# A change to a kernel

A Trainium2 kernel in raw Bass. Each change is traced through the code before it is run; then its result is given, and at the end why.

## The inputs

From the reference program:

~~~python
D_MODEL = 1024
BATCH = 1
SEQ = 1024
DEPTH = 1
DEC_BATCH = 8
DEC_SEQ = 4
PAST_LEN = 1024
PAGE_SIZE = 128
PLE_DIM = 256
GROUP_W = D_MODEL // 4
CONV_W = 3
POOL_WINDOWS = (2, 4, 8, 16)
POOL_GW = GROUP_W // len(POOL_WINDOWS)
POOL_BUF = max(POOL_WINDOWS) - 1
DSA_HEADS = 4
DSA_HD = GROUP_W // DSA_HEADS
IDX_HEADS = 8
IDX_HD = 64
IDX_SCALE = IDX_HEADS ** -0.5 * IDX_HD ** -0.5
TOPK_MAX = 256
DIFF_HEADS = 4
DIFF_VD = GROUP_W // DIFF_HEADS
DIFF_QD = DIFF_VD // 2
D_FF = 2816
Q_BLOCK = 128
EPS = 1e-6
SPLIT_SIZES = (GROUP_W, GROUP_W, GROUP_W,
               GROUP_W,
               DSA_HEADS * DSA_HD, DSA_HD, DSA_HD,
               IDX_HEADS * IDX_HD, IDX_HEADS, IDX_HD,
               DIFF_HEADS * 2 * DIFF_QD, DIFF_HEADS * 2 * DIFF_QD, DIFF_HEADS * DIFF_VD)
D_IN = sum(SPLIT_SIZES)
kernel_name = 'hymba_style_hybrid_decode_step'
~~~

The reference program's inputs, by name, type and shape:

~~~text
x_prompt: float32 [1, 1024, 1024]
x_sample: float32 [8, 4, 1024]
state_conv_a: float32 [1, 8, 2, 256]
state_pool: float32 [1, 8, 15, 256]
state_ffn: float32 [1, 8, 2, 2816]
cache_c_k: float32 [80, 1, 128, 64]
cache_c_v: float32 [80, 1, 128, 64]
cache_c_idx: float32 [80, 1, 128, 64]
cache_d_k: float32 [80, 1, 128, 4, 64]
cache_d_v: float32 [80, 1, 128, 4, 64]
page_table: int32 [8, 8]
p_prompt: float32 [1, 1, 1024, 256]
p_sample: float32 [1, 8, 4, 256]
norm_mix: float32 [1, 1024]
w_in: float32 [1, 1024, 2760]
conv_a: float32 [1, 3, 256]
pool_maps: float32 [1, 4, 64, 64]
pool_scale: float32 [1, 256]
diff_lambda: float32 [1, 4, 32]
diff_subln: float32 [1, 64]
w_out: float32 [1, 1024, 1024]
norm_ffn: float32 [1, 1024]
w_gate: float32 [1, 1024, 2816]
w_up: float32 [1, 1024, 2816]
conv_ffn: float32 [1, 3, 2816]
w_down: float32 [1, 2816, 1024]
norm_ple: float32 [1, 1024]
w_ple_gate: float32 [1, 1024, 1024]
w_ple: float32 [1, 256, 1024]
norm_final: float32 [1024]
~~~

## The kernel

This version passes the check below. Parts that the changes do not touch are left out, as marked.

~~~python
import math
from contextlib import ExitStack
import numpy as np
import concourse.bass as bass
from concourse import mybir
P = 128
D = 1024
KC = D // P
SEQ, DB, DT = 1024, 8, 4
NS = DB * DT
NT = SEQ + NS
QT = SEQ // P
# ... lines 13 to 33 left out
PROJ = ([(name, c) for c in range(2) for name in ("gc", "gh", "gb")] + [("ka", 0)] + [("qi", j) for j in range(4)]
        + [("cv", 0), ("dv", 0), ("dv", 1), ("pv", 0), ("pv", 1), ("dk", 0), ("dk", 1), ("dq", 0), ("dq", 1), ("cq", 0), ("cq", 1)])
NZ = len(PROJ)
# ... lines 37 to 50 left out
W_OUT = NZ
# ... lines 52 to 76 left out
QUANTA = [("pa", n, 0, 24, n) for n in range(NZ)]
ORDER = list(range(NZ))
for b in range(NZ):
# ... lines 80 to 100 left out
NFIRST = len(ORDER)
# ... lines 102 to 134 left out
        place = 4 * (u // 2) + u % 2
    else:
        v = u - NU_A
        place = 4 * (IDX_STEP + v // 6) + (0, 0, 1, 1, 2, 3)[v % 6]
# ... lines 139 to 145 left out
    for place, w in places:
# ... lines 147 to 150 left out
N_PB, N_OUT = 2 * NZ * 24, KC * 24
# ... lines 152 to 169 left out
for n in range(NZ):
# ... lines 171 to 173 left out
FREE_AT, HI_AT, LO_AT, CONV_AT, TANH_AT, MUL_AT, AH_AT, AL_AT = ({} for _ in range(8))
# ... lines 175 to 177 left out
for n in range(NZ, NQ):
# ... lines 179 to 191 left out
for s in range(NZ + 2, NFIRST):
    first = limit(FIRST_Q[s])
    at = put(HI_AT, min(DONE[LAST_Q[s - 3]] + 2, first), s)
    put(LO_AT, min(at + 1, first), s)
# ... lines 196 to 244 left out
for n in range(NN):
# ... lines 246 to 249 left out
    USES += MISC_AT.get(n, [])
# ... lines 251 to 254 left out
def build(nc, d):
# ... lines 256 to 258 left out
    with ExitStack() as ctx:
        def sb(name, shape, dt=f32):
            return ctx.enter_context(nc.sbuf_tensor(name, shape, dt))
        def sem(name):
            return ctx.enter_context(nc.semaphore(name))
# ... lines 264 to 267 left out
        AT_W = AT_Z + NZS * NT
# ... lines 269 to 284 left out
        wr = at("wr", [P, 3, KC, P], AT_W)
        wl = at("wl", [P, 3, KC, P], AT_W, f32r)
        wh = at("wh", [P, 3, KC, P], AT_W + 3 * KC * P, f32r)
# ... lines 288 to 341 left out
        spill = nc.dram_tensor("score_spill", (P, SC_N), f32, kind="Internal").ap()
        def c_(name, rows=P):
            at, n = CONST[name]
            return cst[0:rows, at:at + n]
        def early_(name, rows=P):
            at, n = EARLY[name]
            return early[0:rows, at:at + n]
        def p_(name):
            at, n = PARAM[name]
            return par[:, at:at + n]
        def bank(j):
            return ps8[:, j]
        def flat(u, rows=slice(0, P)):
            return ps8[rows, 2 * (u % 2):2 * (u % 2) + 2].rearrange("p a b -> p (a b)")
        samples = lambda a: a[:, SEQ:NT].rearrange("p (b t) -> p b t", t=DT)
        part_a, part_b = slice(0, NA), slice(NA, NT)
        class Chain:
            def __init__(self, eng, name):
                self.eng, self.sem, self.n, self.offset = eng, sem(name), 0, 0
            def link(self, ins):
                self.n += 1
                ins.then_inc(self.sem, 1)
                self.eng.wait_ge(self.sem, self.offset + self.n)
            def enter(self, passes, links):
                self.start, self.passes, self.links = self.n, passes, links
            def pass_of(self, j):
                self.offset = self.links * j
            def leave(self):
                assert self.n == self.start + self.links
                self.n, self.offset = self.start + self.passes * self.links, 0
            def mark(self, ins):
                self.n += 1
                ins.then_inc(self.sem, 1)
                return self.n
            def until(self, mark):
                self.eng.wait_ge(self.sem, mark)
        s_const, s_early, pt_in = sem("constants_loaded"), sem("early_constants"), sem("page_table_loaded")
        outs_stored = sem("outputs_stored")
# ... lines 380 to 386 stand in the diff
        def split_hi(act, slot, load_no):
            act.wait_ge(w_raw[slot], 16 * load_no)
            nc.scalar.activation(wh[:, slot], wr[:, slot], ACT.Copy).then_inc(w_hi, 1)
        def hi_of(act, s):
            split_hi(act, s % 3, s // 3 + 1)
        def split_lo(dve, s, slot):
            dve.wait_ge(w_hi, s + 1)
            nc.vector.tensor_tensor(wl[:, slot], wr[:, slot], wh[:, slot].bitcast(f32), ALU.subtract).then_inc(w_lo, 1)
        def lo_of(dve, s):
            split_lo(dve, s, s % 3)
        def load_block(sp, block, slot):
            src = d["weights"][block] if type(block) is int else d["weights"][bass.ds(block, 1)].rearrange("o p k m -> p (o k) m")
            sp.dma_start(wr[:, slot], src).then_inc(w_raw[slot], 16)
        def three(t, w_at, x_at, k):
            return ((wh, wl, wh)[t])[:, w_at, k], (x_at[0], x_at[0], x_at[1])[t]
        class Norm:
            def __init__(self, signals, turn, src, gain, rows, sums, factors, split=None):
                self.turn, self.signals = turn, signals
                self.src, self.gain, self.rows, self.sums, self.factors = src, p_(gain), rows, sums, factors
                self.split = split
                self.width = factors.shape[-1]
                self.full, self.rest = self.width // P, self.width % P
                self.sq, self.sum, self.stat, self.std, self.diag, self.bcast, self.xn, self.hi, self.lo, self.rec = signals
            def until(self, eng, signal, value):
                each = {self.sq: KC, self.sum: KC - 1, self.xn: KC, self.hi: KC, self.lo: KC}.get(signal, 1)
                eng.wait_ge(signal, self.turn * each + value)
            def tiles(self):
                return [(t, P if t < self.full else self.rest) for t in range(self.full + (self.rest > 0))]
            def square(self, act, k):
                if k >= 3:
                    self.until(act, self.sum, k - 2)
                nc.scalar.activation(self.rows[0 if k == 0 else 1 + k % 2], self.src(k), ACT.Square).then_inc(self.sq, 1)
            def add(self, dve, k):
                self.until(dve, self.sq, k + 1)
                if k > 1:
                    self.until(dve, self.sum, k - 1)
                nc.vector.tensor_tensor(self.rows[0], self.rows[0], self.rows[1 + k % 2], ALU.add).then_inc(self.sum, 1)
            def pe_sums(self, pe):
# ... lines 425 to 468 left out
            def dve_lo(self, dve, k):
                self.until(dve, self.hi, k + 1)
                nc.vector.tensor_tensor(self.split[1][:, k], self.rows[1 + k % 2], self.split[0][:, k].bitcast(f32),
                                        ALU.subtract).then_inc(self.lo, 1)
# ... lines 473 to 498 left out
        k_in, dk_in, dv_in = sem("idx_pages"), sem("diff_keys"), sem("diff_values")
        c_in = [sem("dsa_pages0"), sem("dsa_pages1")]
        zeroed, copied, wsel_set = sem("sample_zeroed"), sem("sample_copied"), sem("wsel_set")
        qis_copied = sem("idx_samples_copied")
        sidx_mm, sidx_relu, sscore_mm, sscored = sem("sidx_product"), sem("sidx_relu"), sem("sscore_product"), sem("sample_scored")
        dsq, drstd, dy = sem("dhead_squares"), sem("dhead_rstd"), sem("dhead_out")
        sc_saved, ssc_saved = (sem("scores_saved"), 16 * len(TILES)), (sem("sample_scores_saved"), 16)
        sc_back, ssc_back = (sem("scores_back"), 16 * len(TILES)), (sem("sample_scores_back"), 16)
        y_hi_a, y_lo_a, x_again_a, h_out_a = sem("mixer_hi_a"), sem("mixer_lo_a"), sem("x_again_a"), sem("residual_mixed_a")
        ag_cp, ag_conv, ag_tanh, a_mul = sem("gate_copied_a"), sem("gate_convolved_a"), sem("gate_tanh_a"), sem("gate_times_up_a")
        a_hi, a_lo, h_ffn_a = sem("mlp_hi_a"), sem("mlp_lo_a"), sem("residual_mlp_a")
        def real(n):
            return sum(item[0] != "none" for item in ITEMS[:max(n, 0)])
        def maps_of(n):
            return {"none": 0, "dsa": 1}.get(ITEMS[n][0], 2)
        def unit(n, m=0):
            return sum(maps_of(a) for a in range(n)) + m
        def tile_no(n):
            return sum(item[0] in PROMPT for item in ITEMS[:n]) // 4
        def diff_tiles(n):
            return sum(item[0] == "diff" for item in ITEMS[:n]) // 4
        def in_a(n):
            return n < A_END
        def logits(n, m=0):
            return (Pb_a if in_a(n) else Pb_b)[:, 2 if m else n % 2]
        def probs_t(n):
            return (PT_a if in_a(n) else PT_b)[:, n % 2]
        def causal(i):
            return CM[:, SEQ - (i + 1) * P:SEQ]
        def sample_mask(i):
            return SC[:, SC_AT[i]:SC_AT[i] + (i + 1) * P] if i in TILES else SC_a[:, :]
        SCALE = {"diff": DIFF_SCALE, "sdiff": DIFF_SCALE, "dsa": DSA_SCALE, "sdsa": DSA_SCALE}
        LAST_A_UNIT = unit(A_END)
        def freed(n):
            kind, f, c = QUANTA[n][:3]
            return {"pa": (evac, f + 1), "pb": (evac, NZ + 2 * f + c + 1), "out": (h_out_a, f + 1), "g": (ag_cp, f + 1),
                    "u": (a_mul, f + 1), "d": (h_ffn_a, KC * f + c + 1)}[kind]
        def pe_quantum(pe, n, j):
# ... lines 537 to 543 stand in the diff
                    pe.wait_ge(y_lo_a, KC)
                    pe.wait_ge(x_again_a, 16 * KC)
                if (kind, f) == ("g", 0):
                    pe.wait_ge(h_out_a, KC)
                    norm_ffn_a.until(pe, norm_ffn_a.lo, KC)
                if kind == "d":
                    pe.wait_ge(a_lo, 2 * f + 2)
            k, t = j // 3, j % 3
            if kind == "d":
                cols = slice(0, NA)
                w, x = three(t, s % 3, (ah_a[:, (2 * f + k) % 3], al_a[:, (2 * f + k) % 3]), 4 * k + c % 4)
            elif kind == "pb":
                cols = slice(0, CB)
                w, x = three(t, s % 3, (xh_b[:, k, c * CB:(c + 1) * CB], xl_b[:, k, c * CB:(c + 1) * CB]), k)
            else:
                cols = slice(0, NA)
                w, x = three(t, s % 3, (xh_a[:, k], xl_a[:, k]), k)
            last = nc.tensor.matmul(out[:, cols], w, x, start=j == 0, stop=j == count - 1)
            if j == count - 1:
                last.then_inc(dense_mm, 1)
        def pe_first_projection(pe):
            for n in range(NZ):
                for j in range(24):
                    if n == 0 and j % 3 == 0:
                        norm_a.until(pe, norm_a.lo, j // 3 + 1)
                    pe_quantum(pe, n, j)
                if n == 7:
                    norm_b.pe_sums(pe)
                if n == 9:
                    norm_b.pe_bcast(pe)
            norm_b.until(pe, norm_b.lo, KC)
        def pe_dense(pe, place):
            for a in issue(place):
                pe_quantum(pe, *MM[a])
        def z_of(name, j):
            return {"gc": (Z, GC), "gh": (Z, GH), "gb": (H, GB), "qi": (Z, QI), "cv": (Z, CV), "dv": (Z, DV), "pv": (H, PV),
                    "dk": (Z, DK), "dq": (H, DQ), "cq": (H, CQ)}[name], j
        def act_evacuate(act, n):
# ... lines 582 to 597 left out
        def act_first_projection(act):
            for n in range(NZ + 1):
                if n:
                    act_evacuate(act, n - 1)
                if 3 <= n + 2 < NZ + 2:
# ... lines 603 to 611 left out
        def act_dense(act, place):
            for n in FREE_AT.get(place, ()):
# ... lines 614 to 621 left out
            for f in TANH_AT.get(place, ()):
                act.wait_ge(ag_conv, f + 1)
                nc.scalar.activation(ge_a[:, f % 2, 0:NA], gv_a[:, f % 2, 0:NA], ACT.Tanh).then_inc(ag_tanh, 1)
            for f in AH_AT.get(place, ()):
# ... lines 626 to 628 left out
                nc.scalar.activation(ah_a[:, f % 3], gv_a[:, f % 2, 0:NA], ACT.Copy).then_inc(a_hi, 1)
            for s in HI_AT.get(place, ()):
                hi_of(act, s)
        def dve_first_projection(dve, link):
            for n in range(NZ + 1):
                if 3 <= n + 2 < NZ + 2:
                    lo_of(dve, n + 2)
                if n < 4:
                    for k in (2 * n, 2 * n + 1):
                        if k:
                            norm_b.add(dve, k)
                if n == 9:
                    norm_b.dve_diag(dve)
                if 10 <= n < 18:
                    norm_b.dve_split(dve, n - 10, n - 9)
                if n in (3, 6):
                    dve_conv(dve, link, n // 3 - 1, False)
                if n in (16, 17):
                    dve_pool(dve, link, n - 16, False)
        def dve_dense(dve, link, place):
            for n in FREE_AT.get(place, ()):
                kind, f, c = QUANTA[n][:3]
                if kind == "out":
                    dve.wait_ge(dense_mm, n + 1)
                    nc.vector.tensor_tensor(H[:, f, part_a], H[:, f, part_a], bank(6 + n % 2)[:, 0:NA], ALU.add).then_inc(h_out_a, 1)
                if kind == "d":
                    dve.wait_ge(dense_mm, n + 1)
                    if f:
                        dve.wait_ge(h_ffn_a, KC * (f - 1) + c + 1)
                    nc.vector.tensor_tensor(H[:, c, part_a], H[:, c, part_a], bank(6 + n % 2)[:, 0:NA], ALU.add).then_inc(h_ffn_a, 1)
            for f in CONV_AT.get(place, ()):
                dve_gate_conv(dve, link, f)
            for f in MUL_AT.get(place, ()):
                v, n = gv_a[:, f % 2, 0:NA], Q_OF["u", f, 0]
                dve.wait_ge(ag_tanh, f + 1)
                link(nc.vector.scalar_tensor_tensor(v, ge_a[:, f % 2, 0:NA], 1.0, v, ALU.add, ALU.mult))
                dve.wait_ge(dense_mm, n + 1)
                nc.vector.tensor_tensor(v, v, bank(6 + n % 2)[:, 0:NA], ALU.mult).then_inc(a_mul, 1)
# ... lines 667 to 674 stand in the diff
                dve.wait_ge(a_lo, f - 1)
            nc.vector.memset(e[:, 0:2], 0.0)
            link(nc.vector.tensor_scalar(w, p_("conv_ffn")[:, 3 * f:3 * f + 3], 0.5, None, ALU.mult))
            dve.wait_ge(ag_cp, f + 1)
            nc.vector.tensor_copy(gtail[:, f], e[:, NA:NA + 2])
            link(nc.vector.tensor_scalar(v, e[:, 0:NA], w[:, 0:1], None, ALU.mult))
            link(nc.vector.scalar_tensor_tensor(v, e[:, 1:NA + 1], w[:, 1:2], v, ALU.mult, ALU.add))
            nc.vector.scalar_tensor_tensor(v, e[:, 2:NA + 2], w[:, 2:3], v, ALU.mult, ALU.add).then_inc(ag_conv, 1)
        scratch = TN_b[:, :, :].rearrange("p a t -> p (a t)")
        def dve_conv(dve, link, c, second):
            cols, w = (part_b, NBP) if second else (part_a, NA)
            first = cols.start
            dve.wait_ge(evac, NZ + 2 * PROJ.index(("gb", c)) + 2 if second else PROJ.index(("gb", c)) + 1)
            n = 2 + w + (DB * 6 if second else 0)
            off = 0 if second else 3 * NA
            buf = at_scratch(off, 2 * n)
            U, T = buf[:, 0:n], buf[:, n:2 * n]
            k = p_("conv_a")[:, 3 * c:3 * c + 3]
            tok = lambda a: samples(a)
            if second:
                Us, Ts = (a[:, 2 + w:n].rearrange("p (b t) -> p b t", t=6) for a in (U, T))
                dve.wait_ge(s_early, 16)
                nc.vector.tensor_copy(U[:, 0:2], utail[:, c])
                nc.vector.tensor_copy(Us[:, :, 0:2], early_("st_conv").rearrange("p (c b t) -> p c b t", c=2, t=2)[:, c])
                nc.vector.tensor_tensor(Us[:, :, 2:6], tok(Z[:, GC + c]), tok(Z[:, GH + c]), ALU.mult)
            else:
                nc.vector.memset(U[:, 0:2], 0.0)
            link(nc.vector.tensor_tensor(U[:, 2:2 + w], Z[:, GC + c, first:first + w], Z[:, GH + c, first:first + w], ALU.mult))
            if not second:
                nc.vector.tensor_copy(utail[:, c], U[:, w:w + 2])
            link(nc.vector.tensor_scalar(T[:, 0:n - 2], U[:, 0:n - 2], k[:, 0:1], None, ALU.mult))
            link(nc.vector.scalar_tensor_tensor(T[:, 0:n - 2], U[:, 1:n - 1], k[:, 1:2], T[:, 0:n - 2], ALU.mult, ALU.add))
            link(nc.vector.scalar_tensor_tensor(T[:, 0:n - 2], U[:, 2:n], k[:, 2:3], T[:, 0:n - 2], ALU.mult, ALU.add))
            if second:
                nc.vector.tensor_tensor(tok(H[:, GB + c]), tok(H[:, GB + c]), Ts[:, :, 0:DT], ALU.mult)
                nc.vector.tensor_copy(ST[:, c, 0, 0:2], U[:, w:w + 2])
                nc.vector.tensor_copy(ST[:, c, 1:1 + DB, 0:2], Us[:, :, 4:6])
            nc.vector.tensor_tensor(H[:, GB + c, first:first + w], H[:, GB + c, first:first + w], T[:, 0:w], ALU.mult).then_inc(conv_done, 1)
# ... lines 713 to 715 left out
        def dve_pool(dve, link, c, second):
            cols, w = (part_b, NBP) if second else (part_a, NA)
            first = cols.start
            dve.wait_ge(evac, NZ + 2 * PROJ.index(("pv", c)) + 2 if second else PROJ.index(("pv", c)) + 1)
# ... lines 720 to 739 left out
            def finish(half, sums, win):
# ... lines 741 to 743 left out
                if not second:
                    table = c_("inv_cnt")[r, 16 * c:16 * c + 16]
                    link(nc.vector.tensor_tensor(small[r, 0:16], sums[r, off:off + 16], table, ALU.mult))
                    link(nc.vector.tensor_tensor(small[r, 0:16], small[r, 0:16], x[r, 0:16], ALU.subtract))
                last = nc.vector.scalar_tensor_tensor(x[r], sums[r, off:off + w], inv, x[r], ALU.mult, ALU.subtract)
                if second:
                    link(last)
                    return nc.vector.scalar_tensor_tensor(tok[r], s_of(sums)[r, :, off:off + DT], inv, tok[r], ALU.mult, ALU.subtract)
# ... lines 752 to 769 left out
        def pe_misc(pe, use):
            pe_use(pe, use)
            kind = use[0]
            if kind == "v":
                t = use[1]
                w, cols = (P, slice(t * P, t * P + P)) if t < QT else (NS, slice(SEQ, NT))
                pe.wait_ge(evac, NZ if t < TA else NZ + 2 * PROJ.index(("dv", 1)) + 2)
# ... lines 777 to 815 left out
        def pe_idx_unit(pe, u):
            i, a, w, p = UNITS[u]
            if u == 0:
                pe.wait_ge(evac, NZ)
            if u == NU_A:
                pe.wait_ge(evac, 3 * NZ)
# ... lines 822 to 863 left out
        def act_idx_samples(act):
            act.wait_ge(evac, NZ + 2 * PROJ.index(("qi", 3)) + 2)
# ... lines 866 to 907 left out
        class Top:
# ... lines 909 to 980 left out
            def ties(self, dve, link, js, first, final):
# ... lines 982 to 988 left out
                if final:
                    link(nc.vector.tensor_tensor(self.col(KK), self.col(KK), self.col(CNT), ALU.subtract))
# ... lines 991 to 1015 left out
        def dve_stage(dve, link, n, p):
            s = A_STAGE_AT.get((n, p))
# ... lines 1018 to 1027 left out
            s = B_STAGE_AT.get((n, p))
# ... lines 1029 to 1042 left out
        def act_stage(act, n, p):
            s = B_STAGE_AT.get((n, p))
            if type(s) is int:
                top_b.act_step(act, s, act_junk)
        def dve_lambda(dve, link):
# ... lines 1048 to 1054 left out
            link(nc.vector.tensor_tensor(small[:, 32:33], lamw[:, 3:4], lamw[:, 2:3], ALU.subtract))
# ... lines 1056 to 1166 left out
        def pe_mixers(pe, place):
            n, p = divmod(place, 4)
            for u in UNITS_AT.get(place, ()):
# ... lines 1170 to 1184 left out
            if p == 2:
                for use in MISC_AT.get(n, ()):
# ... lines 1187 to 1261 left out
        def dve_mix_a(dve):
            for k in range(KC):
                dve.wait_ge(y_hi_a, k + 1)
                nc.vector.tensor_tensor(xl_a[:, k], H[:, k, part_a], xh_a[:, k].bitcast(f32), ALU.subtract).then_inc(y_lo_a, 1)
# ... lines 1266 to 1268 left out
        def act_mixers(act, place):
            n, p = divmod(place, 4)
            for u in UNITS_AT.get(place, ()):
# ... lines 1272 to 1284 left out
            if p == 2:
                for use in MISC_AT.get(n, ()):
# ... lines 1287 to 1408 left out
        def dve_mixers(dve, chain, place):
            link = chain.link
            n, p = divmod(place, 4)
            for u in UNITS_AT.get(place, ()):
# ... lines 1413 to 1447 left out
                norm_ffn_a.dve_diag(dve)
            if place in (4 * B_FIRST + 3, 4 * B_FIRST + 4):
                k = 4 * (place - 4 * B_FIRST - 3)
                norm_ffn_a.dve_split(dve, k, k + 4)
        STORES = [("c_k", Z[0:HD, KC2], "ka", 0), ("c_idx", Z[0:HD, KI2], "ka", 0), ("c_v", Z[0:HD, CV], "cv", 0)]
        STORES += [("d_v", Z[:, DV + j], "dv", j) for j in range(2)] + [("d_k", Z[:, DK + j], "dk", j) for j in range(2)]
        LAST_UNIT_AT = {max(p for p, us in UNITS_AT.items() if TILE_UNITS[i] - 1 in us): j for j, i in enumerate(TILES)}
        SEARCHED_AT = [4 * n + p for (n, p), s in B_STAGE_AT.items() if s == ("mask", NTOP - 1)][0]
        def pool_spill(pool, j):
            at, S, rows = arrays_b[j]
            pool.dma_start(spill[0:rows, at:at + S], SC[0:rows, at:at + S]).then_inc((sc_saved if j < NTOP - 1 else ssc_saved)[0], 16)
        def pool_mixers(pool, place):
            n, p = divmod(place, 4)
            if p == 0 and ends_tile(n - 3) and ITEMS[n - 3][0] == "diff":
                pool.wait_ge(ss_ready, diff_tiles(n - 3) + 1)
                nc.gpsimd.tensor_tensor(rs4[:, 16:20], rs4[:, 12:16], neghalf[:, 0:4], ALU.pow).then_inc(head_rstd, 1)
            for name, src, block_name, j in STORES:
                if place == pos_after(block_name, j) + 1:
                    pool.wait_ge(evac, NZ + 2 * PROJ.index((block_name, j)) + 2)
                    pool.dma_start(d[name][j] if name[0] == "d" else d[name], src).then_inc(outs_stored, 16)
            if place == 4 * MIX_STEP + 2:
                for k in range(KC):
                    pool.wait_ge(y_lo_a, k + 1)
                    pool.dma_start(H[:, k, part_a], d["xT"][k, :, part_a]).then_inc(x_again_a, 16)
            if place in LAST_UNIT_AT:
                j = LAST_UNIT_AT[place]
                pool.wait_ge(idx_acc, TILE_UNITS[TILES[j]])
                pool_spill(pool, j)
            if place == 4 * SIDX_STEP + 3:
                pool.wait_ge(sscored, 1)
                pool_spill(pool, NTOP - 1)
                pool.dma_start(d["st_mix"], ST[:, :, :, :]).then_inc(mix_stored, 16)
            if place == 4 * B_FIRST:
                norm_ffn_a.pool(pool)
            if place == SEARCHED_AT:
                pool.wait_ge(top_b.searched, 1)
                for j in (NTOP - 1, *range(NTOP - 1)):
                    at, S, rows = arrays_b[j]
# ... lines 1486 to 1491 stand in the diff
            return src.rearrange("o p c -> p (o c)")
        def sp_idx_page(sp, b, g):
            if (b, g) == (0, 0):
                sp.wait_ge(pt_in, 16)
                sp.wait_ge(dense_mm, 3 * NZ)
            r = slice(HD * (b % 2), HD * (b % 2) + HD)
            page = page_no(sp, b * NPG + g)
            sp.dma_start(kring[r, b // 2, g], one(d["c_pages"][bass.ds(page, 1), HD:P, 0:P])).then_inc(k_in, 16)
        def sp_diff_keys(sp, b, g):
            if (b, g) == (0, 0):
                sp.wait_ge(sidx_mm, 1)
                sp.wait_ge(idx_mm, NU)
            elif g == 0:
                sp.wait_ge(qk_mm, unit(SDIFF[b - 1]) + 1)
            page = page_no(sp, b * NPG + g)
            sp.dma_start(pages[:, g * 512:g * 512 + 256], one(d["d_pages"][bass.ds(page, 1), :, 0:256])).then_inc(dk_in, 16)
        def sp_diff_values(sp, b, g):
            if g == 0 and b:
                sp.wait_ge(pv_mm, real(SDIFF[b - 1]) + 1)
            page = page_no(sp, b * NPG + g)
            sp.dma_start(pages[:, g * 512 + 256:g * 512 + 512], one(d["d_pages"][bass.ds(page, 1), :, 256:512])).then_inc(dv_in, 16)
        def sp_dsa_page(sp, j, b, g):
            if (b, g) == (0, 0):
                sp.wait_ge(pv_mm, real(SDIFF[DB - 1] if j < 2 else SDSA[j - 2]) + 1)
            r = slice(HD * b, HD * b + HD)
            page = page_no(sp, (2 * j + b) * NPG + g)
            sp.dma_start(dsa_keys(j)[r, g * P:(g + 1) * P], one(d["c_pages"][bass.ds(page, 1), 0:HD, 0:P])).then_inc(c_in[j % 2], 16)
            sp.dma_start(dsa_values(j, b)[:, g], one(d["c_pages"][bass.ds(page, 1), :, P:P + HD])).then_inc(c_in[j % 2], 16)
        def sp_second_part(sp):
            at = {}
            for s in range(NZ + 3, NFIRST):
                at.setdefault(max(DONE[LAST_Q[s - 3]], 0), []).append(s)
            for place in range(NPOS):
                if place == 0:
                    sp.wait_ge(dense_mm, NZ)
                    sp.dma_start(early[:, :], d["early"]).then_inc(s_early, 16)
                for b, g in IDX_PAGES_AT.get(place, ()):
                    sp_idx_page(sp, b, g)
                for b, g in KEYS_AT.get(place, ()):
                    sp_diff_keys(sp, b, g)
                for b, g in VALUES_AT.get(place, ()):
                    sp_diff_values(sp, b, g)
                for j, b, g in DSA_PAGES_AT.get(place, ()):
                    sp_dsa_page(sp, j, b, g)
                for s in at.get(place, ()):
                    sp.wait_ge(dense_mm, LAST_Q[s - 3] + 1)
                    load_block(sp, ORDER[s], s % 3)
        OB, FB = NFIRST, NFIRST + KC
        PL, PG = FB + 3 * FC, FB + 3 * FC + 2
        NLOADS = PG + KC
        BLOCK_OFF = W_OUT - OB
        y_hi_b, y_lo_b = sem("mixer_hi_b"), sem("mixer_lo_b")
        x_again_b = [sem(f"x_again_b{k}") for k in range(2)]
        h_out = sem("residual_mixed_b")
        st_loaded, st_stored, mix_stored = sem("ffn_state_loaded"), sem("ffn_state_stored"), sem("mixer_state_stored")
        w_conv, g_cp, g_conv, g_silu = sem("conv_weights_copied"), sem("gate_copied"), sem("gate_convolved"), sem("gate_silu")
        act_mul, b_hi, b_lo = sem("gate_times_up"), sem("mlp_hi"), sem("mlp_lo")
        d_mm, h_ffn = sem("down_product"), sem("residual_mlp")
        p_in, p_hi, p_lo = sem("ple_loaded"), sem("ple_hi"), sem("ple_lo")
        ple_mm, ple_cp = sem("ple_product"), sem("ple_copied")
        s_gate, h_ple = sem("ple_gate"), sem("residual_ple")
        y_rows = [sem("y_row0"), sem("y_row1")]
        def product_b(pe, first_bank, slot, ready=None):
            order = [(k, c) for k in range(KC) for c in range(2)] if ready else [(k, c) for c in range(2) for k in range(KC)]
            for k, c in order:
                if ready and c == 0:
                    ready(k)
                cols = slice(c * CB, (c + 1) * CB)
                for t in range(3):
                    w, x = three(t, slot, (xh_b[:, k, cols], xl_b[:, k, cols]), k)
                    last = nc.tensor.matmul(bank(first_bank + c)[:, 0:CB], w, x, start=k == 0 and t == 0, stop=k == KC - 1 and t == 2)
            return last
        def act_mix_b(act):
            act.wait_ge(dy, 2)
            act.wait_ge(use_cp, len(USES))
            act.wait_ge(dense_mm, NQ)
            for k in range(KC):
                nc.scalar.activation(xh_b[:, k], H[:, k, part_b], ACT.Copy).then_inc(y_hi_b, 1)
        def dve_mix_b(dve):
            for k in range(KC):
                dve.wait_ge(y_hi_b, k + 1)
# ... lines 1573 to 1579 stand in the diff
        def act_out(act):
            for m in range(KC):
                act.wait_ge(w_used, m + 1)
                hi_of(act, OB + m + 2)
                if m:
                    act.wait_ge(h_out, m)
                    norm_ffn_b.square(act, m - 1)
            act.wait_ge(h_out, KC)
            norm_ffn_b.square(act, KC - 1)
        def two_chunks(a):
            return a.rearrange("p (c t) -> p c t", c=2)
        def dve_out(dve):
            for m in range(KC):
                dve.wait_ge(w_used, m + 1)
                dve.wait_ge(x_again_b[m // 4], 64)
                h = two_chunks(H[:, m, part_b])
                nc.vector.tensor_tensor(h, h, ps8[:, 4 * (m % 2):4 * (m % 2) + 2, 0:CB], ALU.add).then_inc(h_out, 1)
                lo_of(dve, OB + m + 2)
                if m >= 2:
                    norm_ffn_b.add(dve, m - 1)
            norm_ffn_b.add(dve, KC - 1)
        def gate_block(g, q, s):
            return FB + 2 * q + (0 if s == 0 else 6 * g - 2)
        def gate_slot(q, s):
            return (FB + 2 * q + (0 if s == 0 else 4)) % 3
        def gate_load(g, q, s, ahead):
            n = FB + 2 * q + ahead + (0 if s == 0 else 4)
            return n // 3 + 1 if s == 0 else n // 3 + 1 + 2 * (g - 1)
        def down_block(g, s):
            return FB + 6 * g + (8 if s < GROUPS - 1 else 4)
        def down_slot(s):
            return (FB + (8 if s < GROUPS - 1 else 4)) % 3
        def gates_used(g, q):
            return KC + 4 * g + 2 * q + 1
        def down_bank(v):
            return bank((2, 3, 6, 7)[v % 4])[:, 0:CB]
        def chunk(a, f):
            return a[:, bass.ds(f, 1)].rearrange("p o x y -> p (o x) y")
        def pe_gate_up(pe, g, s):
# ... lines 1619 to 1629 stand in the diff
        V = 2 * KC
        def pe_down(pe, g, s):
# ... lines 1632 to 1638 stand in the diff
                    if s or v >= 4:
                        pe.wait_ge(h_ffn, g * V + v - 3)
                    for q in range(2):
                        cols = slice(c * CB, (c + 1) * CB)
                        for t in range(3):
                            w, x = three(t, slot, (ah_b[:, s % 2, q, cols], al_b[:, s % 2, q, cols]), 4 * q + m % 4)
                            last = nc.tensor.matmul(down_bank(v), w, x, start=q == 0 and t == 0, stop=q == 1 and t == 2)
                    last.then_inc(d_mm, 1)
        REST = CB - NS
        def act_gate_up(act, g, s):
            for q in range(2):
                f, slot = 2 * g + q, gate_slot(q, s)
                act.wait_ge(w_used, gates_used(g, q))
                split_hi(act, (slot + 2) % 3, gate_load(g, q, s, 2))
                if s:
                    act.wait_ge(g_conv, f - 1)
                e = ge_b[:, q]
                nc.scalar.activation(e[:, 2:2 + CB], bank(0)[:, 0:CB], ACT.Copy)
                nc.scalar.activation(e[:, 2 + CB:2 + NBP], bank(1)[:, 0:REST], ACT.Copy)
                nc.scalar.activation(e[:, 2 + NBP:].rearrange("p (b t) -> p b t", t=6)[:, :, 2:6],
                                     bank(1)[:, REST:CB].rearrange("p (b t) -> p b t", t=DT), ACT.Copy).then_inc(g_cp, 1)
                act.wait_ge(g_conv, f + 1)
                nc.scalar.activation(gv_b[:, q, 0:EXT - 2], gv_b[:, q, 0:EXT - 2], ACT.Silu).then_inc(g_silu, 1)
                act.wait_ge(w_used, gates_used(g, q) + 1)
                split_hi(act, slot, gate_load(g, q, s, 3))
                act.wait_ge(act_mul, f + 1)
                if s >= 2:
                    act.wait_ge(d_mm, (g - 1) * V)
                nc.scalar.activation(ah_b[:, s % 2, q], gu_b[:, q], ACT.Copy).then_inc(b_hi, 1)
        def act_down(act, g, s):
            slot = down_slot(s)
            base = FB + (8 if s < GROUPS - 1 else 4)
            for half in range(2):
                act.wait_ge(d_mm, g * V + KC * (half + 1))
                split_hi(act, (slot + half + 2) % 3, (base + half + 2) // 3 + 1 + 2 * g)
        def dve_gate_up(dve, chain, g, s):
            link = chain.link
            for q in range(2):
# ... lines 1677 to 1702 left out
        def dve_rest(dve, g, q, s):
            dve.wait_ge(b_hi, 2 * g + q + 1)
            nc.vector.tensor_tensor(al_b[:, s % 2, q], gu_b[:, q], ah_b[:, s % 2, q].bitcast(f32), ALU.subtract).then_inc(b_lo, 1)
        def dve_down(dve, g, s):
            for m in range(KC):
                if m == 1 and s + 1 < GROUPS:
                    split_lo(dve, down_block(g, s) + 1, (down_slot(s) + 1) % 3)
# ... lines 1710 to 1718 left out
                if m % 4 == 3:
                    split_lo(dve, down_block(g, s) + m // 4 + 2, (down_slot(s) + m // 4 + 2) % 3)
# ... lines 1721 to 1739 left out
        def sp_last_part(sp):
            for n in range(OB, OB + 3):
                sp.wait_ge(dense_mm, LAST_Q[n - 3] + 1)
                load_block(sp, n + BLOCK_OFF, n % 3)
            for n in range(OB + 3, FB + 4):
                sp.wait_ge(w_used, n - 3 - OB + 1)
                load_block(sp, n + BLOCK_OFF, n % 3)
            def load_group(s, g):
                n = FB + 4 + 6 * (g - 1)
                before = [(w_used, KC + 2), (w_used, KC + 3), (w_used, KC + 4)] if s == 1 else [
                    (w_used, KC + 4 * g), (d_mm, g * V - 2 * V + KC), (d_mm, g * V - V)]
                before += [(w_used, KC + 4 * g + 1), (w_used, KC + 4 * g + 2), (w_used, KC + 4 * g + 3)]
                for j, (what, value) in enumerate(before):
                    sp.wait_ge(what, value)
                    load_block(sp, n + j + BLOCK_OFF, (FB + 4 + j) % 3)
            load_group(1, 1)
            with sp.Fori(2, GROUPS) as g:
                load_group(2, g)
            for n, what, value in ((PL - 2, w_used, KC + 4 * GROUPS), (PL - 1, d_mm, (GROUPS - 2) * V + KC), (PL, d_mm, (GROUPS - 1) * V),
                                   (PL + 1, d_mm, (GROUPS - 1) * V + KC), (PG, d_mm, GROUPS * V), (PG + 1, ple_mm, 12), (PG + 2, ple_mm, 24)):
                sp.wait_ge(what, value)
                load_block(sp, n + BLOCK_OFF, n % 3)
            for m in range(3, KC):
                sp.wait_ge(w_used, KC + 4 * GROUPS + m - 2)
                load_block(sp, PG + m + BLOCK_OFF, (PG + m) % 3)
        def pool_ple(pool):
            pool.wait_ge(act_mul, FC)
            pool.wait_ge(b_lo, FC)
            for k in range(2):
                pool.dma_start(praw[:, k], d["pT"][k]).then_inc(p_in, 16)
            pool.dma_start(d["st_ffn"], st_out[:, :, :, :]).then_inc(st_stored, 16)
        def act_ple_split(act):
            act.wait_ge(p_in, 32)
            act.wait_ge(d_mm, ALL_FF)
            for k in range(2):
                nc.scalar.activation(ph[:, k], praw[:, k], ACT.Copy).then_inc(p_hi, 1)
        def dve_ple_split(dve):
            for k in range(2):
                dve.wait_ge(p_hi, k + 1)
                nc.vector.tensor_tensor(pl[:, k], praw[:, k], ph[:, k].bitcast(f32), ALU.subtract).then_inc(p_lo, 1)
        def pe_ple(pe):
            pe.wait_ge(p_lo, 2)
# ... lines 1782 to 1788 stand in the diff
                        pe.wait_ge(ple_cp, v - 1)
                    for q in range(2):
                        cols = slice(c * TC, (c + 1) * TC)
                        for t in range(3):
                            w, x = three(t, n % 3, (ph[:, q, cols], pl[:, q, cols]), 4 * q + m % 4)
                            last = nc.tensor.matmul(bank(3 + 4 * (v % 2))[:, 0:TC], w, x, start=q == 0 and t == 0, stop=q == 1 and t == 2)
                    last.then_inc(ple_mm, 1)
        def act_ple(act, m):
            for c in range(3):
                v = 3 * m + c
                act.wait_ge(ple_mm, v + 1)
                nc.scalar.activation(PP[m][:, c * TC:(c + 1) * TC], bank(3 + 4 * (v % 2))[:, 0:TC], ACT.Copy).then_inc(ple_cp, 1)
            if m % 4 == 3:
                hi_of(act, PL + m // 4 + 2)
# ... lines 1803 to 1809 stand in the diff
                for k, c in order:
                    if m == 0 and c == 0:
                        norm_ple.until(pe, norm_ple.lo, k + 1)
                    cols = slice(c * TC, (c + 1) * TC)
                    for t in range(3):
                        w, x = three(t, n % 3, (xh[:, k, cols], xl[:, k, cols]), k)
                        last = nc.tensor.matmul(bank(4 * (m % 2) + c)[:, 0:TC], w, x, start=k == 0 and t == 0, stop=k == KC - 1 and t == 2)
                last.then_inc(w_used, 1)
        def act_ple_gate(act):
            for m in range(KC):
                act.wait_ge(w_used, KC + 4 * GROUPS + m + 1)
                if m + 2 < KC:
                    hi_of(act, PG + m + 2)
                if m >= 2:
                    act.wait_ge(h_ple, m - 1)
                nc.scalar.activation(SG[:, m % 2].rearrange("p (c t) -> p c t", c=3), ps8[:, 4 * (m % 2):4 * (m % 2) + 3, 0:TC],
                                     ACT.Sigmoid).then_inc(s_gate, 1)
                if m:
                    act.wait_ge(h_ple, m)
                    norm_final.square(act, m - 1)
            act.wait_ge(h_ple, KC)
            norm_final.square(act, KC - 1)
        def dve_ple_gate(dve, link):
            for m in range(KC):
                if m + 2 < KC:
                    lo_of(dve, PG + m + 2)
                dve.wait_ge(s_gate, m + 1)
                link(nc.vector.tensor_tensor(SG[:, m % 2], SG[:, m % 2], PP[m], ALU.mult))
                nc.vector.tensor_tensor(H[:, m], H[:, m], SG[:, m % 2], ALU.add).then_inc(h_ple, 1)
                if m >= 2:
                    norm_final.add(dve, m - 1)
            norm_final.add(dve, KC - 1)
        def final_row_free(dve, k):
            dve.wait_ge(y_rows[k % 2], 16 * (k // 2))
        norm_final.wait_row = final_row_free
        def sp_store(sp):
            for k in range(KC):
                norm_final.until(sp, norm_final.xn, k + 1)
# ... lines 1848 to 1850 left out
        def _(sp):
# ... lines 1852 to 1857 left out
            for n in range(3, NZ + 3):
# ... lines 1859 to 1891 left out
        def _(act):
# ... lines 1893 to 1905 left out
            for n in (OB, OB + 1):
# ... lines 1907 to 1925 left out
        def _(dve):
# ... lines 1927 to 1938 left out
            for s in range(3):
                lo_of(dve, s)
# ... lines 1941 to 1945 left out
            for n in (OB, OB + 1):
                lo_of(dve, n)
# ... lines 1948 to 1956 left out
            for half in range(2):
                lo_of(dve, PG + half)
# ... lines 1959 to 2122 left out
~~~

## The check

Each version is built for the chip and then run in the instruction-level simulator with its race detector on. The run must end, and the outputs must be finite and agree with the reference within bounds. A version can fail by a data race, a semaphore race, a deadlock, NaN or inf, wrong values, a read of memory that it has not written, or a refusal by the build. The simulator fills memory that was never written with NaN and refuses most reads of bytes that still belong to an earlier tile.

## Change 1, to the kernel above

~~~diff
--- before.py
+++ after.py
@@ -380,7 +380,8 @@
         x_loaded, xb_loaded = ([sem(f"x_loaded{name}{k}") for k in range(KC // 2)] for name in "ab")
         ones_set, masks_set = sem("ones_set"), sem("masks_set")
         w_raw = [sem(f"w_raw{s}") for s in range(3)]
-        w_hi, w_lo = sem("w_hi_split"), sem("w_lo_split")
+        w_hi, w_lo, w_lo_pool = sem("w_hi_split"), sem("w_lo_split"), sem("w_lo_split_by_pool")
+        BY_POOL = NFIRST - NZ - 2
         dense_mm = sem("dense_products")
         w_used = sem("w_used")
         evac = sem("evacuated")
@@ -537,7 +538,10 @@
             kind, f, c, count, s = QUANTA[n]
             out = bank(6 + n % 2)
             if j == 0:
-                pe.wait_ge(w_lo, s + 1)
+                if s < NZ + 2:
+                    pe.wait_ge(w_lo, s + 1)
+                else:
+                    pe.wait_ge(w_lo_pool, s - NZ - 1)
                 if n >= 2:
                     pe.wait_ge(*freed(n - 2))
                 if (kind, f) == ("out", 0):
@@ -667,8 +671,6 @@
             for f in AL_AT.get(place, ()):
                 dve.wait_ge(a_hi, f + 1)
                 nc.vector.tensor_tensor(al_a[:, f % 3], gv_a[:, f % 2, 0:NA], ah_a[:, f % 3].bitcast(f32), ALU.subtract).then_inc(a_lo, 1)
-            for s in LO_AT.get(place, ()):
-                lo_of(dve, s)
         def dve_gate_conv(dve, link, f):
             e, v, w = ge_a[:, f % 2], gv_a[:, f % 2, 0:NA], small[:, 34 + 3 * (f % 2):37 + 3 * (f % 2)]
             if f >= 2:
@@ -1486,6 +1488,9 @@
                     pool.dma_start(SC[0:rows, at:at + S], spill[0:rows, at:at + S]).then_inc((sc_back if j < NTOP - 1 else ssc_back)[0], 16)
             if place == 4 * (SDIFF_TAIL + 1) + 2:
                 pool_sdiff(pool)
+            for s in LO_AT.get(place, ()):
+                pool.wait_ge(w_hi, s + 1)
+                nc.gpsimd.tensor_tensor(wl[:, s % 3], wr[:, s % 3], wh[:, s % 3].bitcast(f32), ALU.subtract).then_inc(w_lo_pool, 1)
         def page_no(sp, no):
             return sp.value_load(ptab[0:1, bass.ds(no, 1)], min_val=0, max_val=d["c_pages"].shape[0] - 1)
         def one(src):
@@ -1573,7 +1578,7 @@
                 nc.vector.tensor_tensor(xl_b[:, k], H[:, k, part_b], xh_b[:, k].bitcast(f32), ALU.subtract).then_inc(y_lo_b, 1)
         def pe_out(pe):
             for m in range(KC):
-                pe.wait_ge(w_lo, OB + m + 1)
+                pe.wait_ge(w_lo, OB + m + 1 - BY_POOL)
                 if m >= 2:
                     pe.wait_ge(h_out, m - 1)
                 product_b(pe, 4 * (m % 2), (OB + m) % 3, None if m else lambda k: pe.wait_ge(y_lo_b, k + 1)).then_inc(w_used, 1)
@@ -1619,11 +1624,11 @@
             for q in range(2):
                 f, n, slot = 2 * g + q, gate_block(g, q, s), gate_slot(q, s)
                 first = s == 0 and q == 0
-                pe.wait_ge(w_lo, n + 1)
+                pe.wait_ge(w_lo, n + 1 - BY_POOL)
                 if not first:
                     pe.wait_ge(g_cp, f)
                 product_b(pe, 0, slot, (lambda k: norm_ffn_b.until(pe, norm_ffn_b.lo, k + 1)) if first else None).then_inc(w_used, 1)
-                pe.wait_ge(w_lo, n + 2)
+                pe.wait_ge(w_lo, n + 2 - BY_POOL)
                 if not first:
                     pe.wait_ge(act_mul, f)
                 product_b(pe, 4, (slot + 1) % 3).then_inc(w_used, 1)
@@ -1632,7 +1637,7 @@
             pe.wait_ge(b_lo, 2 * g + 2)
             for m in range(KC):
                 if m % 4 == 0:
-                    pe.wait_ge(w_lo, down_block(g, s) + m // 4 + 1)
+                    pe.wait_ge(w_lo, down_block(g, s) + m // 4 + 1 - BY_POOL)
                 slot = (down_slot(s) + m // 4) % 3
                 for c in range(2):
                     v = 2 * m + c
@@ -1782,7 +1787,7 @@
             pe.wait_ge(h_ffn, ALL_FF)
             for m in range(KC):
                 n = PL + m // 4
-                pe.wait_ge(w_lo, n + 1)
+                pe.wait_ge(w_lo, n + 1 - BY_POOL)
                 for c in range(3):
                     v = 3 * m + c
                     if v >= 2:
@@ -1803,7 +1808,7 @@
         def pe_gate(pe):
             for m in range(KC):
                 n = PG + m
-                pe.wait_ge(w_lo, n + 1)
+                pe.wait_ge(w_lo, n + 1 - BY_POOL)
                 if m >= 2:
                     pe.wait_ge(s_gate, m - 1)
                 order = [(k, c) for k in range(KC) for c in range(3)] if m == 0 else [(k, c) for c in range(3) for k in range(KC)]
~~~

### Trace

1. Hunks in order.
 - Semaphores: adds `w_lo_pool` and `BY_POOL = NFIRST - NZ - 2`.
 - `pe_quantum`: the weight wait becomes `w_lo` for `s < NZ + 2`, otherwise `w_lo_pool >= s - NZ - 1`.
 - `dve_dense`: the `LO_AT` loop is removed.
 - `pool_mixers`: gains the `LO_AT` loop at its end, with a `w_hi` wait and a `nc.gpsimd.tensor_tensor` that reads `wr`, `wh` and writes `wl` in slot `s % 3`.
 - `pe_out`, `pe_gate_up` (twice), `pe_down`, `pe_ple`, `pe_gate`: `w_lo` thresholds drop by `BY_POOL`.

2. Who increments `w_lo` now? `PROJ` has 6 + 1 + 4 + 11 = 22 entries, so NZ = 22. DVE does `for s in range(3): lo_of(dve, s)`, giving s = 0, 1, 2. `dve_first_projection` then runs n = 0..22 under `3 <= n + 2 < NZ + 2`: n = 1 gives s = 3, and n = 21 gives s = 23. That makes 24 increments, numbers 0..23, which is NZ + 2. The PE test `s < NZ + 2` covers exactly s = 0..23, with waits 1..24. The boundary agrees.

3. The moved range. `for s in range(NZ + 2, NFIRST)` puts s = 24..NFIRST-1 into `LO_AT`, so NFIRST - 24 Pool increments follow, equal to `BY_POOL`. PE for s = 24 waits for 24 - 22 - 1 = 1, for s = 25 waits for 2, and for s = NFIRST-1 waits for NFIRST - 24. The first, middle and last values match one increment each, provided that Pool issues s in ascending order. DVE needed that same order under its old cumulative `w_lo`, and the Pool loop walks the same table by place.

4. Later thresholds. After the dense phase DVE does `for n in (OB, OB + 1): lo_of(dve, n)` with OB = NFIRST. These are increments 25 and 26. `pe_out` at m = 0 waits for NFIRST + 1 - (NFIRST - 24) = 25, and at m = 1 for 26. `dve_out` at m = 0 then splits OB + 2, number 27, and m = 2 waits for 27. In the loop, `gate_block(g, q, s) + 1 - BY_POOL` shifts the affine expression by a constant, and so does `down_block`. `split_lo` on DVE still waits for `w_hi >= s + 1`, unshifted, which is right because all hi splits remain on ACT and in `w_hi`. All six tail waits that name `w_lo` on PE in the printed lines are shifted. For `pe_ple`, n = PL waits for PL + 1 - BY_POOL, which counts DVE splits 0..23 and OB..PL. Consistent.

5. Could Pool write `wl` while PE still reads the previous block in that slot? Take s = 27, slot 0, previous s = 24. SP does `sp.wait_ge(dense_mm, LAST_Q[s - 3] + 1)` and then `load_block`, which increments `w_raw[0]`. ACT `split_hi` waits for `w_raw` and increments `w_hi`, and Pool waits for `w_hi >= 28`. PE matmuls complete in program order by the Trainium skill's tensor-engine page, so `dense_mm` past the last quantum of block 24 covers every read of that `wl`. For s = 24 and its predecessor 21, the load comes from the first-part SP loop `for n in range(3, NZ + 3)`, whose body is left out and unchanged. That predecessor's `wl` was written by DVE and read by PE before the reload.

6. Could SP overwrite `wr`, or ACT overwrite `wh`, while Pool still reads block 24? The reload of slot 0 needs `dense_mm` for block 24, whose first matmul waits for `w_lo_pool >= 1`. That increment is attached to the Pool instruction and fires when all eight cores are done. ACT's next `wh` write comes behind that reload. Both write-after-read pairs close through `w_lo_pool`.

7. Handover to DVE. DVE writes `wl[:, OB % 3]`, last written by Pool for OB - 3. `lo_of(dve, OB)` waits for `w_hi >= OB + 1`. The chain back is `w_raw`, then `dense_mm >= LAST_Q[OB - 3] + 1` in `sp_last_part`, then PE's `w_lo_pool` wait. Ordered without any same-engine help.

8. Operand legality. All three operands of the new instruction are SBUF, 128 partitions, 8 by 128 fp32-width elements. The Trainium skill forbids GpSimd PSUM, and none of these operands is there. Two equal fp32-width inputs with subtract form an ordinary elementwise op, and Pool already issues `nc.gpsimd.tensor_tensor` with `ALU.pow`. The output dtype is f32r, as on DVE, so the value is the same difference. The Trainium skill does not say that Pool may not write f32r. Each Q7 core reads and writes only its own 16 partitions of `wl`, `wr` and `wh`, so the warning about Q7 cores reading each other's partitions has no pair here.

9. Does Pool's queue order create a cycle? Pool runs the split after every other duty of its place. Its waits there are on `ss_ready`, `evac`, `y_lo_a`, `idx_acc`, `sscored`, `top_b.searched` and whatever sits in `norm_ffn_a.pool` and `pool_sdiff`. A cycle forms if one of these depends on a PE quantum whose block Pool has not yet split. Usual placement: hi at `DONE[LAST_Q[s - 3]] + 2`, lo one later, both capped by `limit(FIRST_Q[s])`. The spill wait at a `LAST_UNIT_AT` place is a tight one: DVE's unit work there depends on PE's unit of that place. If the cap put lo at the very place of the first quantum, and PE ran `pe_dense` ahead of `pe_mixers`, PE would wait for Pool and Pool for PE. `limit` and the call order are left out, so nothing printed establishes this.

10. The `MIX_STEP` duty: Pool waits for `y_lo_a`, produced from ACT's hi copies and DVE's differences. Pool then issues the reload of `H`, and `("out", 0)` on PE waits for `x_again_a`. A lo split at that place comes after the DMA issue, not its completion, and needs only `w_hi`. At `SEARCHED_AT` Pool waits for DVE's search, which no longer contains weight splits. No cycle appears in these.

11. What went with the removed DVE block? DVE lost a `w_hi` wait, and PE lost indirect ordering behind DVE. The remaining quanta name their own producers: `freed(n - 2)` for the bank, `y_lo_a`, `x_again_a`, `norm_ffn_a.lo`, `a_lo`. For "pb" the `xl_b` reads sit behind `norm_b.until(pe, norm_b.lo, KC)`. DVE's reads of the quanta's results in banks 6 and 7 wait for `dense_mm`, and the reuse after them waits for `h_out_a`, `a_mul` or `h_ffn_a`. The printed dense path needs nothing from the lost edge. Mixer lines are left out.

12. Weighing: every count and slot handover closes. The riskiest new access is Pool's write of `wl[:, s % 3]` against PE's reads of block s - 3, closed by `dense_mm >= LAST_Q[s - 3] + 1` through `w_raw` and `w_hi`. The residual doubt is a same-place Pool cycle, with a hidden ordering that relied on DVE behind it. The forecast is a pass.

Verdict before the run: it passes the check (chance of passing: 73 in 100).

### Result

The version passed the check. It also gave the right result on a Trainium2 chip.

## Why change 1 passed

A near version failed with a semaphore race:

~~~text
SemaphoreRace: PE (I-12277) waits for semaphore $118 w_lo_split >= 24, which can be met by DVE (I-7413) (incremented it to 24) and also by Pool (I-4715) (incremented it to 25): on hardware the wait may pass after either.
~~~

From that version to this one (the hunks that bear on the fault; 4 others are left out):

~~~diff
--- before.py
+++ after.py
@@ -381,5 +381,6 @@
         ones_set, masks_set = sem("ones_set"), sem("masks_set")
         w_raw = [sem(f"w_raw{s}") for s in range(3)]
-        w_hi, w_lo = sem("w_hi_split"), sem("w_lo_split")
+        w_hi, w_lo, w_lo_pool = sem("w_hi_split"), sem("w_lo_split"), sem("w_lo_split_by_pool")
+        BY_POOL = NFIRST - NZ - 2
         dense_mm = sem("dense_products")
         w_used = sem("w_used")
@@ -538,5 +539,8 @@
             out = bank(6 + n % 2)
             if j == 0:
-                pe.wait_ge(w_lo, s + 1)
+                if s < NZ + 2:
+                    pe.wait_ge(w_lo, s + 1)
+                else:
+                    pe.wait_ge(w_lo_pool, s - NZ - 1)
                 if n >= 2:
                     pe.wait_ge(*freed(n - 2))
@@ -1487,5 +1491,5 @@
             for s in LO_AT.get(place, ()):
                 pool.wait_ge(w_hi, s + 1)
-                nc.gpsimd.tensor_tensor(wl[:, s % 3], wr[:, s % 3], wh[:, s % 3].bitcast(f32), ALU.subtract).then_inc(w_lo, 1)
+                nc.gpsimd.tensor_tensor(wl[:, s % 3], wr[:, s % 3], wh[:, s % 3].bitcast(f32), ALU.subtract).then_inc(w_lo_pool, 1)
         def page_no(sp, no):
             return sp.value_load(ptab[0:1, bass.ds(no, 1)], min_val=0, max_val=d["c_pages"].shape[0] - 1)
@@ -1575,5 +1579,5 @@
         def pe_out(pe):
             for m in range(KC):
-                pe.wait_ge(w_lo, OB + m + 1)
+                pe.wait_ge(w_lo, OB + m + 1 - BY_POOL)
                 if m >= 2:
                     pe.wait_ge(h_out, m - 1)
~~~

Moving the dense-phase low splits to Pool gives the count of ready `wl` blocks a second producer. The delicate place is the handover from block 23, DVE's last before the moved range, to block 24, Pool's first.

The near version had both engines increment `w_lo`. PE's wait for block 23 was `w_lo >= 24`. The message says that DVE's increment to 24 can meet it, and so can Pool's increment to 25. The only wait written with Pool's split is `pool.wait_ge(w_hi, s + 1)`, and the printed lines put no order between it and DVE's split of block 23. A total cannot tell which engine finished, so PE could pass with block 23 not yet split. The rule behind the message is that an increment which a wait does not count must be ordered after that wait or after the increments that it counts.

Here Pool has `.then_inc(w_lo_pool, 1)`, and PE chooses by block: `w_lo` for `s < NZ + 2`, otherwise `w_lo_pool` with `s - NZ - 1`. Block 23 waits for DVE's 24, block 24 for Pool's 1. Each semaphore has one producer engine in the printed lines. `BY_POOL` then takes Pool's share out of the later thresholds: `pe_out` at m = 0 waits for `OB + 1 - BY_POOL` = 25, DVE's next split.

In the kernel before the change DVE made all these increments itself, in queue order.

The trace in hindsight. The forecast was right. Steps 2 to 4 decided it: 24 DVE splits, then Pool counted from 1, then DVE's 25 at `pe_out`. All recount correctly. The trace never asked whether an unordered Pool increment could meet a DVE wait. Its per-producer counts close that risk, but it does not name it, although this is what the near version failed on.

Step 5's first-part reload and step 9 rested on left-out lines, and step 8 left f32r output on Pool open. The result settles that this build accepts the Pool instruction, that no deadlock over placement occurred, and that the chip run gave the right values.

To carry over. When part of a counted series of splits moves to another engine, either keep the old semaphore and check that each increment of it, by either engine, that a wait on it does not count is ordered after that wait or after the increments that it counts, or give the new engine a semaphore of its own and check that every later threshold on the old one drops by exactly the number moved.
